# A change to a kernel

A Trainium2 kernel in Tile for eight cores. Each change is traced through the code before it is run; then its result is given, and at the end why.

## The reference

~~~python
import math
import jax, jax.numpy as jnp
from jax import lax
import numpy as np
D_MODEL = 1024
BATCH = 1
SEQ = 256
DEPTH = 2
CONV_WIDTH = D_MODEL // 2
CONV_HEAD_DIM = 64
N_CONV_HEADS = CONV_WIDTH // CONV_HEAD_DIM
CONV_K = 3
SSM_WIDTH = D_MODEL - CONV_WIDTH
SSM_GROUP = 16
SSM_GROUPS = SSM_WIDTH // SSM_GROUP
SSM_STATE = 64
MIX_WIDTH = CONV_WIDTH + SSM_WIDTH
IN_COLS = 3 * CONV_WIDTH + SSM_WIDTH
D_FF = ((8 * D_MODEL // 3 + 127) // 128) * 128
PLE_DIM = 256
EPS = 1e-6
DT_MIN = 1e-3
DT_MAX = 1e-1
kernel_name = "hymba_style_conv_s5_macaron_trunk"
def rmsnorm(x, g):
    xf = x.astype(jnp.float32)
    xf = xf * lax.rsqrt(jnp.mean(xf * xf, axis=-1, keepdims=True) + EPS)
    return (xf * g.astype(jnp.float32)).astype(x.dtype)
def swiglu(u, w_gate, w_up, w_down):
    return (jax.nn.silu(u @ w_gate) * (u @ w_up)) @ w_down
def short_conv_group(z_b, z_c, z_v, conv_w, conv_b):
    v = z_c * z_v
    rhs = conv_w.astype(v.dtype)[:, None, :]
    y = lax.conv_general_dilated(
        v, rhs, window_strides=(1,), padding=[(CONV_K - 1, 0)],
        dimension_numbers=("NWC", "WIO", "NWC"), feature_group_count=CONV_WIDTH)
    return z_b * (y + conv_b.astype(v.dtype))
def s5_group(u_s, A_re, A_im, B_re, B_im, C_re, C_im, D, log_dt, glu_w, glu_b):
    f32 = jnp.float32
    bsz, L, _ = u_s.shape
    u = u_s.astype(f32).reshape(bsz, L, SSM_GROUPS, SSM_GROUP)
    ar, ai = A_re.astype(f32), A_im.astype(f32)
    dt = jnp.exp(log_dt.astype(f32))[:, None]
    mag = jnp.exp(ar * dt)
    ph = ai * dt
    lb_re, lb_im = mag * jnp.cos(ph), mag * jnp.sin(ph)
    nr, ni = lb_re - 1.0, lb_im
    den = ar * ar + ai * ai
    f_re = (nr * ar + ni * ai) / den
    f_im = (ni * ar - nr * ai) / den
    br, bi = B_re.astype(f32), B_im.astype(f32)
    bb_re = f_re[..., None] * br - f_im[..., None] * bi
    bb_im = f_re[..., None] * bi + f_im[..., None] * br
    bu_re = jnp.einsum("blgh,gph->blgp", u, bb_re)
    bu_im = jnp.einsum("blgh,gph->blgp", u, bb_im)
    a_re = jnp.broadcast_to(lb_re[None, None], (1, L, SSM_GROUPS, SSM_STATE))
    a_im = jnp.broadcast_to(lb_im[None, None], (1, L, SSM_GROUPS, SSM_STATE))
    def combine(e1, e2):
        a1r, a1i, b1r, b1i = e1
        a2r, a2i, b2r, b2i = e2
        return (a1r * a2r - a1i * a2i,
                a1r * a2i + a1i * a2r,
                a2r * b1r - a2i * b1i + b2r,
                a2r * b1i + a2i * b1r + b2i)
    _, _, h_re, h_im = lax.associative_scan(combine, (a_re, a_im, bu_re, bu_im), axis=1)
    y = (jnp.einsum("blgp,ghp->blgh", h_re, C_re.astype(f32))
         - jnp.einsum("blgp,ghp->blgh", h_im, C_im.astype(f32))
         + D.astype(f32) * u)
    y = y.reshape(bsz, L, SSM_WIDTH)
    zg = jax.nn.gelu(y)
    out = zg * jax.nn.sigmoid(zg @ glu_w.astype(f32) + glu_b.astype(f32))
    return out.astype(u_s.dtype)
def setup_float32(seed: int = 0) -> dict:
    key = jax.random.key(0)
    ks = iter(jax.random.split(key, 40))
    nrm = lambda shape, s: jax.random.normal(next(ks), shape, jnp.float32) * s
    gain = lambda shape: 1.0 + nrm(shape, 0.02)
    n = jnp.arange(SSM_STATE, dtype=jnp.float32)
    log_dt = jax.random.uniform(next(ks), (DEPTH, SSM_GROUPS), jnp.float32,
                                math.log(DT_MIN), math.log(DT_MAX))
    return {
        "x": nrm((BATCH, SEQ, D_MODEL), 1.0),
        "p": nrm((DEPTH, BATCH, SEQ, PLE_DIM), 1.0),
        "ffn1_norm": gain((DEPTH, D_MODEL)),
        "ffn1_w_gate": nrm((DEPTH, D_MODEL, D_FF), D_MODEL ** -0.5),
        "ffn1_w_up": nrm((DEPTH, D_MODEL, D_FF), D_MODEL ** -0.5),
        "ffn1_w_down": nrm((DEPTH, D_FF, D_MODEL), D_FF ** -0.5),
        "mix_norm": gain((DEPTH, D_MODEL)),
        "w_in": nrm((DEPTH, D_MODEL, IN_COLS), D_MODEL ** -0.5),
        "conv_w": nrm((DEPTH, CONV_K, CONV_WIDTH), CONV_K ** -0.5),
        "conv_b": nrm((DEPTH, CONV_WIDTH), 0.02),
        "ssm_A_re": -0.5 + nrm((DEPTH, SSM_GROUPS, SSM_STATE), 0.01),
        "ssm_A_im": math.pi * n + nrm((DEPTH, SSM_GROUPS, SSM_STATE), 0.01),
        "ssm_B_re": nrm((DEPTH, SSM_GROUPS, SSM_STATE, SSM_GROUP), (2 * SSM_GROUP) ** -0.5),
        "ssm_B_im": nrm((DEPTH, SSM_GROUPS, SSM_STATE, SSM_GROUP), (2 * SSM_GROUP) ** -0.5),
        "ssm_C_re": nrm((DEPTH, SSM_GROUPS, SSM_GROUP, SSM_STATE), (2 * SSM_STATE) ** -0.5),
        "ssm_C_im": nrm((DEPTH, SSM_GROUPS, SSM_GROUP, SSM_STATE), (2 * SSM_STATE) ** -0.5),
        "ssm_D": nrm((DEPTH, SSM_GROUPS, SSM_GROUP), 1.0),
        "ssm_log_dt": log_dt,
        "glu_w": nrm((DEPTH, SSM_WIDTH, SSM_WIDTH), SSM_WIDTH ** -0.5),
        "glu_b": nrm((DEPTH, SSM_WIDTH), 0.02),
        "conv_out_norm": gain((DEPTH, CONV_WIDTH)),
        "ssm_out_norm": gain((DEPTH, SSM_WIDTH)),
        "w_out": nrm((DEPTH, MIX_WIDTH, D_MODEL), MIX_WIDTH ** -0.5),
        "ffn2_norm": gain((DEPTH, D_MODEL)),
        "ffn2_w_gate": nrm((DEPTH, D_MODEL, D_FF), D_MODEL ** -0.5),
        "ffn2_w_up": nrm((DEPTH, D_MODEL, D_FF), D_MODEL ** -0.5),
        "ffn2_w_down": nrm((DEPTH, D_FF, D_MODEL), D_FF ** -0.5),
        "ple_norm": gain((DEPTH, D_MODEL)),
        "ple_w_gate": nrm((DEPTH, D_MODEL, D_MODEL), D_MODEL ** -0.5),
        "ple_w_proj": nrm((DEPTH, PLE_DIM, D_MODEL), PLE_DIM ** -0.5),
        "final_norm": gain((D_MODEL,)),
    }
def reference_float32(x, p, ffn1_norm, ffn1_w_gate, ffn1_w_up, ffn1_w_down, mix_norm, w_in,
              conv_w, conv_b, ssm_A_re, ssm_A_im, ssm_B_re, ssm_B_im, ssm_C_re, ssm_C_im,
              ssm_D, ssm_log_dt, glu_w, glu_b, conv_out_norm, ssm_out_norm, w_out,
              ffn2_norm, ffn2_w_gate, ffn2_w_up, ffn2_w_down, ple_norm, ple_w_gate,
              ple_w_proj, final_norm):
    h = x
    for i in range(DEPTH):
        h = h + 0.5 * swiglu(rmsnorm(h, ffn1_norm[i]), ffn1_w_gate[i], ffn1_w_up[i], ffn1_w_down[i])
        z = rmsnorm(h, mix_norm[i]) @ w_in[i]
        z_b = z[..., :CONV_WIDTH]
        z_c = z[..., CONV_WIDTH:2 * CONV_WIDTH]
        z_v = z[..., 2 * CONV_WIDTH:3 * CONV_WIDTH]
        z_s = z[..., 3 * CONV_WIDTH:]
        y_a = short_conv_group(z_b, z_c, z_v, conv_w[i], conv_b[i])
        y_s = s5_group(z_s, ssm_A_re[i], ssm_A_im[i], ssm_B_re[i], ssm_B_im[i],
                       ssm_C_re[i], ssm_C_im[i], ssm_D[i], ssm_log_dt[i], glu_w[i], glu_b[i])
        y = jnp.concatenate([rmsnorm(y_a, conv_out_norm[i]), rmsnorm(y_s, ssm_out_norm[i])], axis=-1)
        h = h + y @ w_out[i]
        h = h + 0.5 * swiglu(rmsnorm(h, ffn2_norm[i]), ffn2_w_gate[i], ffn2_w_up[i], ffn2_w_down[i])
        gate = jax.nn.sigmoid(rmsnorm(h, ple_norm[i]) @ ple_w_gate[i])
        h = h + (p[i] @ ple_w_proj[i]) * gate
    return rmsnorm(h, final_norm)
_drawn_inputs = setup_float32
def setup_float32(seed=0):
    import zlib
    import numpy as np
    out = dict(_drawn_inputs(seed))
    spreads = {}
    factors = {'ffn1_norm': 4.585,
     'conv_b': 4.423,
     'ssm_A_re': 200.0,
     'glu_b': 8.0,
     'conv_out_norm': 19.386,
     'ssm_out_norm': 18.548,
     'ffn2_norm': 7.444,
     'ple_norm': 200.0,
     'final_norm': 21.328,
     'ssm_A_im': 29.952,
     'ssm_B_re': 40.648,
     'ssm_B_im': 41.416,
     'ssm_C_re': 40.936,
     'ssm_C_im': 41.152,
     'ssm_log_dt': 33.232}
    for name, (base, spread) in spreads.items():
        noise = np.random.default_rng([zlib.crc32(name.encode()), seed]).standard_normal(out[name].shape)
        drawn = base * np.exp(spread * noise) if base else spread * noise
        out[name] = __import__('jax').numpy.asarray(drawn.astype(out[name].dtype))
    for name, factor in factors.items():
        out[name] = (out[name] * factor).astype(out[name].dtype)
    return out
def setup_inputs():
    return {k: jnp.asarray(v).astype(jnp.bfloat16) for k, v in setup_float32(0).items()}
def reference(**inputs):
    out = reference_float32(**{k: v.astype(jnp.float32) for k, v in inputs.items()})
    return jax.tree.map(lambda v: v.astype(jnp.bfloat16), out)
~~~

## The kernel

This version passes the check below. Parts that the changes do not touch are left out, as marked.

~~~python
import math
from concourse import mybir
import concourse.bass as bass
BF = mybir.dt.bfloat16
F32 = mybir.dt.float32
I32 = mybir.dt.int32
ALU = mybir.AluOpType
ACTF = mybir.ActivationFunctionType
GROUPS = [list(range(8))]
NG = 2
T = 256
TG = T // NG
L = TG // 8
NC = TG // 4
EPS = 1e-6
RT = 3.8930613786490805e37
RC = -0.3125 * math.sqrt(RT)
RK = RC * math.sqrt(1024.0)
RM = RC * math.sqrt(512.0)
CORES = ("core_a", "core_b", "hbm")
def input_shard_spec():
    col = (None, None, CORES)
    return {
        "ffn1_w_gate": col, "ffn1_w_up": col, "ffn1_w_down": (None, CORES, None),
        "ffn2_w_gate": col, "ffn2_w_up": col, "ffn2_w_down": (None, CORES, None),
        "ssm_A_re": (None, CORES, None), "ssm_A_im": (None, CORES, None),
        "ssm_B_re": (None, CORES, None, None), "ssm_B_im": (None, CORES, None, None),
        "ssm_C_re": (None, CORES, None, None), "ssm_C_im": (None, CORES, None, None),
        "ssm_D": (None, CORES, None), "ssm_log_dt": (None, CORES),
        "conv_w": (None, None, CORES), "conv_b": (None, CORES),
    }
def bc(ap, axis, n):
    a = ap.unsqueeze(axis)
    shape = list(a.shape)
    shape[axis] = n
    return a.to_broadcast(shape)
class View:
    def __init__(self, root, shape, ops, dtype):
        self.root, self.shape, self.ops, self.dtype = root, tuple(shape), ops, dtype
    def _with(self, shape, op, dtype=None):
        return View(self.root, shape, self.ops + (op,), dtype or self.dtype)
    def __getitem__(self, ix):
        ix = ix if isinstance(ix, tuple) else (ix,)
        shape = []
        for n, j in enumerate(self.shape):
            if n >= len(ix):
                shape.append(j)
            elif isinstance(ix[n], slice):
                shape.append(len(range(*ix[n].indices(j))))
        return self._with(shape, lambda a: a[ix])
    def rearrange(self, pat, **sizes):
        left, right = [[t for t in x.replace("(", " ( ").replace(")", " ) ").split()] for x in pat.split("->")]
        def groups(toks):
            res, cur = [], None
            for t in toks:
                if t == "(":
                    cur = []
                elif t == ")":
                    res.append(cur)
                    cur = None
                elif cur is not None:
                    cur.append(t)
                else:
                    res.append([t])
            return res
        sz = dict(sizes)
        for names, n in zip(groups(left), self.shape):
            known = 1
            for x in names:
                known *= sz.get(x, 1)
            for x in names:
                if x not in sz:
                    sz[x] = n // known
        shape = []
        for names in groups(right):
            n = 1
            for x in names:
                n *= sz[x]
            shape.append(n)
        return self._with(shape, lambda a: a.rearrange(pat, **sizes))
    def unsqueeze(self, axis):
        shape = list(self.shape)
        shape.insert(axis, 1)
        return self._with(shape, lambda a: a.unsqueeze(axis))
    def to_broadcast(self, shape):
        return self._with(shape, lambda a: a.to_broadcast(shape))
    def bitcast(self, dt):
        return self._with(self.shape, lambda a: a.bitcast(dt), dt)
    def get(self):
        a = self.root.get()
        for op in self.ops:
            a = op(a)
        return a
class Root:
    def __init__(self, make, name, tag, bufs):
        self.make, self.name, self.tag, self.bufs, self.tile = make, name, tag, bufs, None
    def get(self):
        if self.tile is None:
            self.tile = self.make()
        return self.tile
class Pool:
    def __init__(self, pool, name, bufs):
        self.pool, self.name, self.bufs, self.count = pool, name, bufs, 0
    def tile(self, shape, dt, name, tag=None):
        self.count += 1
        kw = {"tag": tag} if tag else {}
        root = Root(lambda: self.pool.tile(shape, dt, name=name, **kw), "%s.%s.%d" % (self.name, name, self.count),
                    self.name + "." + (tag or name), self.bufs)
        return View(root, shape, (), dt)
class Fixed:
    def __init__(self, tile, name):
        self.t, self.name, self.tag, self.bufs = tile, name, "fixed." + name, 1
    def get(self):
        return self.t
def real(x):
    return x.get() if isinstance(x, View) else x
class Planner:
    class Eng:
        def __init__(self, plan, name, real):
            self.plan, self.name, self.real = plan, name, real
        def __getattr__(self, op):
            real = getattr(self.real, op)
            def call(*a, **k):
                self.plan.add(self.name, op, real, a, k)
            return call
    def __init__(self):
        self.tasks = []
        self.writers, self.readers, self.avail = {}, {}, {}
        self.last_pe = None
        self.filler, self.fill_time, self.pe_end = None, 0.115, 14.0
    @staticmethod
    def free(ap):
        n = 1
        for d in list(ap.shape)[1:]:
            n *= d
        return n
    def brk(self):
        self.last_pe = None
    def new_task(self, eng):
        t = dict(i=len(self.tasks), eng=eng, dur=0.0, lat=0.13, fns=[], deps=set(), tiles={}, at=0.0)
        self.tasks.append(t)
        return t
    def touch(self, t, outs_, ins_):
        for ap in ins_:
            n = ap.root.name
            t["tiles"][n] = ap.root
            t["deps"].update(self.writers.get(n, ()))
            t["at"] = max(t["at"], self.avail.get(n, 0.0))
            self.readers.setdefault(n, set()).add(t["i"])
        for ap in outs_:
            n = ap.root.name
            t["tiles"][n] = ap.root
            t["deps"].update(self.readers.get(n, ()))
            if t["eng"] == "PE":
                t["deps"].update(self.writers.get(n, ()))
            self.writers.setdefault(n, set()).add(t["i"])
        t["deps"].discard(t["i"])
    def add(self, eng, op, fn, a, k):
        aps = [x for x in list(a) + list(k.values()) if isinstance(x, View)]
        out = k["out"] if "out" in k else a[0]
        ins_ = [x for x in aps if x is not out]
        if eng == "PE":
            key = out.root.name
            if self.last_pe is None or self.last_pe[0] != key:
                self.last_pe = (key, self.new_task("PE"))
            t = self.last_pe[1]
            n = self.free(a[2] if op == "matmul" else out)
            t["dur"] += max(0.028, n / 2200.0)
            t["lat"] = 0.2
        else:
            t = self.new_task(eng)
            n = max(self.free(x) for x in [out] + ins_[:1])
            if eng == "V":
                half = op == "tensor_tensor" and all(x.dtype == BF for x in [out] + ins_)
                t["dur"] = 0.07 + n / (1920.0 if half else 960.0)
            else:
                t["dur"] = 0.095 + n / 1300.0
        self.touch(t, [out], ins_)
        t["fns"].append(lambda: fn(*[real(x) for x in a], **{q: real(x) for q, x in k.items()}))
    def special(self, eng, dur, lat, outs_, ins_, fn):
        t = self.new_task(eng)
        t["dur"], t["lat"] = dur, lat
        self.touch(t, outs_, ins_)
        t["fns"].append(fn)
    def run(self, t0):
# ... lines 186 to 195 left out
            for n in t["tiles"]:
# ... lines 197 to 202 left out
        while cand:
# ... lines 204 to 208 left out
                for n, tl in t["tiles"].items():
# ... lines 210 to 226 left out
            for n, tl in t["tiles"].items():
# ... lines 228 to 231 left out
            if t["eng"] == "PE" and self.filler:
                for _ in range(int((st - self.pe_end) * 0.7 / self.fill_time)):
                    self.filler()
                self.pe_end = end
            for f in t["fns"]:
                f()
            for n, tl in t["tiles"].items():
                left[n] -= 1
                if left[n] == 0:
# ... lines 241 to 247 left out
def kernel(tc, ins, outs):
    nc = tc.nc
    out = outs[0]
    V, S, P, PE, SP = nc.vector, nc.scalar, nc.gpsimd, nc.tensor, nc.sync
    pid = SP.partition_id()
    from contextlib import ExitStack
    with ExitStack() as es:
        cst = es.enter_context(tc.sbuf_pool(name="cst", bufs=1))
        wff = es.enter_context(tc.sbuf_pool(name="wff", bufs=2))
        wmx = es.enter_context(tc.sbuf_pool(name="wmx", bufs=2))
        act = es.enter_context(tc.sbuf_pool(name="act", bufs=2))
        prep = es.enter_context(tc.sbuf_pool(name="prep", bufs=1))
        mm = es.enter_context(tc.psum_pool(name="mm", bufs=3))
        sm = es.enter_context(tc.psum_pool(name="sm", bufs=1))
        rp = Pool(es.enter_context(tc.psum_pool(name="rp", bufs=2)), "rp", 2)
        smr = sm
        sm = Pool(sm, "sm", 1)
        mm = Pool(mm, "mm", 3)
        AVAIL = {}
        xrow = cst.tile([32, 1024], BF, name="xrow")
        for g in range(NG):
            SP.dma_start(out=xrow[g * L:(g + 1) * L, :], in_=ins["x"][0, bass.ds(pid * L + g * TG, L), :])
        g1row = cst.tile([8, 128], BF, name="g1row")
        SP.dma_start(out=g1row[:], in_=ins["ffn1_norm"][0, :].rearrange("(k p) -> k p", p=128))
        ident = cst.tile([128, 128], BF, name="ident")
# ... lines 273 to 275 left out
        ones = cst.tile([128, 128], BF, name="ones")
        V.memset(ones[:], 1.0)
        rowsA = prep.tile([32, 128], BF, name="rowsA")
        V.memset(rowsA[:], 0.0)
        vt = {}
        clk = [13.2]
        def arrives(t, nbytes):
            clk[0] += nbytes / 330e3
            AVAIL[id(t)] = clk[0] + 1.7
        SSM = {}
        def load_ssm(E, l):
            rowsS = prep.tile([4, 128], BF, name="rowsS%d" % l)
            Bt = prep.tile([128, 2, 2, 16], BF, name="Bt%d" % l)
            Cn = prep.tile([64, 2, 64], BF, name="Cn%d" % l)
            E.dma_start(out=rowsS[0:2, :], in_=ins["ssm_A_re"][l].rearrange("(s g) p -> s (g p)", g=2))
            E.dma_start(out=rowsS[2:4, :], in_=ins["ssm_A_im"][l].rearrange("(s g) p -> s (g p)", g=2))
            for i, nm in enumerate(("ssm_B_re", "ssm_B_im")):
                E.dma_start(out=Bt[:, i], in_=ins[nm][l].rearrange("(s g) p h -> (g p) s h", g=2))
            for i, nm in enumerate(("ssm_C_re", "ssm_C_im")):
                E.dma_start(out=Cn[:, i], in_=ins[nm][l].rearrange("g h p -> (g h) p"))
            if l == 0:
                AVAIL.update({id(rowsS): 13.2, id(Bt): 14.2, id(Cn): 15.2})
            else:
                arrives(Bt, 500000)
                AVAIL.update({id(x): clk[0] + 2 for x in (rowsS, Bt, Cn)})
            SSM[l] = (rowsS, Bt, Cn)
        ldt = prep.tile([4, 2], BF, name="ldt")
        ldtb = prep.tile([4, 2, 64], BF, name="ldtb")
        P.dma_start(out=ldt[:], in_=ins["ssm_log_dt"][:, :].rearrange("l (s g) -> (l s) g", g=2))
        load_ssm(P, 0)
        AVAIL[id(ldt)] = 12.9
# ... lines 307 to 312 left out
        def load_ffn(l, nm):
            wg = wff.tile([128, 8, 352], BF, name="wg")
            wu = wff.tile([128, 8, 352], BF, name="wu")
            wd = wff.tile([128, 3, 1024], BF, name="wd")
            sg = ins[nm + "_w_gate"][l].rearrange("(k p) f -> p k f", p=128)
            su = ins[nm + "_w_up"][l].rearrange("(k p) f -> p k f", p=128)
            sd = ins[nm + "_w_down"][l]
            for w, src in ((wg, sg), (wu, su)):
                for k in range(0, 8, 4):
                    for pa, pb in ((0, 43), (43, 86), (86, 128)):
                        SP.dma_start(out=w[pa:pb, k:k + 4, :], in_=src[pa:pb, k:k + 4, :])
            for c in range(0, 1024, 512):
                for k in range(2):
                    SP.dma_start(out=wd[:, k, c:c + 512], in_=sd[k * 128:(k + 1) * 128, c:c + 512])
                SP.dma_start(out=wd[0:96, 2, c:c + 512], in_=sd[256:352, c:c + 512])
            arrives(wg, 1024 * 352 * 2)
            arrives(wu, 1024 * 352 * 2)
            arrives(wd, 1024 * 352 * 2)
            Wd[(l, nm)] = (wg, wu, wd)
        load_ffn(0, "ffn1")
        rowsB = prep.tile([128, 128], BF, name="rowsB")
        V.memset(rowsB[:], 0.0)
        RB = {}
        r = 0
        for nm in ("ffn1_norm", "ffn2_norm", "ple_norm"):
            SP.dma_start(out=rowsB[r:r + 16, :], in_=ins[nm][:, :].rearrange("l (k p) -> (l k) p", p=128))
            RB[nm] = r
            r += 16
        SP.dma_start(out=rowsB[r:r + 8, :], in_=ins["final_norm"][:].rearrange("(k p) -> k p", p=128))
        RB["final"] = r
        r += 8
        SP.dma_start(out=rowsB[r:r + 16, 0:64], in_=ins["conv_out_norm"][:, :].rearrange("l (k p) -> (l k) p", p=64))
        SP.dma_start(out=rowsB[r:r + 16, 64:128], in_=ins["ssm_out_norm"][:, :].rearrange("l (k p) -> (l k) p", p=64))
        RB["mixn"] = r
        r += 16
        AVAIL[id(rowsB)] = clk[0] + 4
        def load_mix(l):
            win = wmx.tile([128, 8, 4, 64], BF, name="win")
            for dj, sj in enumerate((3, 1, 0, 2)):
                for k in (0, 4):
                    SP.dma_start(out=win[:, k:k + 4, dj, :],
                                 in_=ins["w_in"][l, k * 128:k * 128 + 512, bass.ds(pid * 64 + sj * 512, 64)].rearrange(
                                     "(k p) c -> p k c", p=128))
            glu = wmx.tile([128, 8, 512], BF, name="glu")
            gsrc = ins["glu_w"][l].rearrange("(r p) n -> p r n", p=64)
            for rr in range(0, 8, 2):
                SP.dma_start(out=glu[64:128, rr:rr + 2, :], in_=gsrc[:, rr:rr + 2, :])
            gb = wmx.tile([128, 512], BF, name="gb")
            V.memset(gb[64:128], 0.0)
            SP.dma_start(out=gb[64:65, :], in_=ins["glu_b"][l:l + 1, :])
            wo = wmx.tile([128, 8, 1024], BF, name="wo", tag="big")
            for rr in range(8):
                for b in range(2):
                    SP.dma_start(out=wo[b * 64:(b + 1) * 64, rr, :],
                                 in_=ins["w_out"][l, b * 512 + rr * 64:b * 512 + rr * 64 + 64, :])
            arrives(win, 2 * 1024 * 256 * 2)
            arrives(glu, 512 * 512 * 2)
            arrives(wo, 1024 * 1024 * 2)
            Wd[(l, "mix")] = (win, glu, gb, wo)
        def load_ple(l):
            wpg = wmx.tile([128, 8, 1024], BF, name="wpg", tag="big")
# ... lines 374 to 377 left out
            wpp = wmx.tile([128, 2, 1024], BF, name="wpp")
# ... lines 379 to 385 left out
        prow = prep.tile([64, 256], BF, name="prow")
        for g in range(NG):
            SP.dma_start(out=prow[g * 2 * L:(g + 1) * 2 * L, :], in_=ins["p"][:, 0, bass.ds(pid * L + g * TG, L), :])
        AVAIL[id(prow)] = clk[0] + 5
        load_mix(0)
        load_ffn(0, "ffn2")
        load_ssm(SP, 1)
        load_ple(0)
        load_ffn(1, "ffn1")
# ... lines 395 to 397 left out
        ones2 = cst.tile([128, 128], BF, name="ones2")
# ... lines 399 to 401 left out
        e0 = cst.tile([128, 32], BF, name="e0")
        V.memset(e0[64:128], 0.0)
        V.memset(e0[64:65, :], 2.0)
        halfpi = cst.tile([128, 1], F32, name="halfpi")
        V.memset(halfpi[:], math.pi / 2)
        epsr = cst.tile([128, 32], BF, name="epsr")
        epsm = cst.tile([128, 32], BF, name="epsm")
# ... lines 409 to 415 left out
        CE = [cst.tile([128, 2, 5, 2, 64], BF, name="CE%d" % l) for l in range(2)]
        BE = [prep.tile([128, 2, 4, 2, 64], BF, name="BE%d" % l) for l in range(2)]
        WB = [[cst.tile([64, 4, 2, 128], BF, name="WB%d%d" % (l, q_)) for q_ in range(2)] for l in range(2)]
        KW = [cst.tile([64, 4, 64], BF, name="KW%d" % l) for l in range(2)]
        CW = [cst.tile([128, 3, 64], BF, name="CW%d" % l) for l in range(2)]
        V.memset(CE[0][:], 0.0)
        V.memset(BE[0][:], 0.0)
        nidx = cst.tile([128, 8], F32, name="nidx")
# ... lines 424 to 426 left out
        for g in range(NG):
            for l in range(2):
                v = cst.tile([128, TG + 2], BF, name="v%d_%d" % (g, l))
                V.memset(v[64:128, 0:2], 0.0)
                vt[(l, g)] = v
        dumm = cst.tile([1, 1], F32, name="dumm")
        V.memset(dumm[:], 0.0)
        dumo = cst.tile([1, 1], F32, name="dumo")
        zeros = cst.tile([128, 256], BF, name="zeros")
        V.memset(zeros[:], 0.0)
        W0 = cst.tile([128, 1], F32, name="W0")
        V.memset(W0[:], 0.0)
        ci = prep.tile([128, 65], F32, name="ci")
        P.iota(ci[:], [[1, 65]], base=0, channel_multiplier=0, allow_small_or_imprecise_dtypes=True)
        plan = Planner()
        V, S, PE = (plan.Eng(plan, n, e) for n, e in (("V", V), ("S", S), ("PE", PE)))
        names = {}
        def wrap(t, shape, dt):
            names[id(t)] = len(names)
            v = View(Fixed(t, "fix%d" % len(names)), shape, (), dt)
            if id(t) in AVAIL:
                plan.avail[v.root.name] = AVAIL[id(t)]
            return v
        def wrapa(t):
            return wrap(t, [int(x) for x in t.shape], t.dtype)
        ident, ones, ones2, e0, halfpi, epsr, epsm, zeros, nidx, W0, dumm, dumo, xrow, g1row, rowsA, rowsB, prow, ldt, ldtb = [
            wrapa(t) for t in (ident, ones, ones2, e0, halfpi, epsr, epsm, zeros, nidx, W0, dumm, dumo, xrow, g1row, rowsA, rowsB, prow, ldt, ldtb)]
        CE, BE, KW, CW = [[wrapa(t) for t in x] for x in (CE, BE, KW, CW)]
        WB = [[wrapa(t) for t in x] for x in WB]
        Wd = {q: tuple(wrapa(t) for t in x) for q, x in Wd.items()}
        SSM = {q: tuple(wrapa(t) for t in x) for q, x in SSM.items()}
# ... lines 458 to 460 left out
        bank = smr.tile([128, 512], F32, name="bank")
        SS = [View(Fixed(bank[:, g * L:(g + 1) * L], "ss%d" % g), (128, L), (), F32) for g in range(NG)]
        h = []
        pt = sm.tile([128, 8, 32], BF, name="tp", tag="yc")
        for k in range(8):
            PE.transpose(pt[:, k, :], xrow[:, k * 128:(k + 1) * 128], ident[0:32, 0:32])
        tg1 = sm.tile([128, 8], BF, name="tg1", tag="yp")
        PE.transpose(tg1[:], g1row[:], ident[0:8, 0:8])
        for g in range(NG):
            hg = cst.tile([128, 8, L], F32, name="h%d" % g)
            V.tensor_copy(hg[:], pt[:, :, g * L:(g + 1) * L])
            h.append(hg)
        g1 = cst.tile([128, 8], F32, name="g1")
        V.tensor_copy(g1[:], tg1[:])
        def xchg(dst, src, stream, lat, **kw):
            def issue():
                with tc.collective(replica_groups=GROUPS, shared_outs=[real(dst)], sems=1, stream=stream) as cc:
                    n = cc.remote_dma_broadcast_einops(real(dst), real(src), remote_sem=cc.sems[0], **kw)
                    cc.wait_inc(cc.sems[0], n, acquire=[real(dst)])
            plan.special("P", 0.1, lat, [dst], [src], issue)
        def rsqrt(ss, shape):
            y = act.tile(shape, F32, name="ny")
            V.tensor_scalar(y[:].bitcast(I32), ss.bitcast(I32), 1, 0x3FFFFFFF, ALU.logical_shift_right, ALU.bitwise_xor)
            t = act.tile(shape, F32, name="nx")
            V.scalar_tensor_tensor(t[:], y[:], RT, ss, ALU.mult, ALU.mult)
            V.tensor_tensor(t[:], t[:], y[:], ALU.mult)
            a = act.tile(shape, F32, name="na")
            V.scalar_tensor_tensor(a[:], t[:], -4.2, t[:], ALU.add, ALU.mult)
            V.scalar_tensor_tensor(a[:], a[:], 7.0, t[:], ALU.add, ALU.mult)
            r = act.tile(shape, F32, name="nr")
            V.scalar_tensor_tensor(r[:], a[:], -7.0, y[:], ALU.add, ALU.mult)
            return r
        def rstd_of(g, sq, lhs, eps):
            ss = SS[g]
            plan.brk()
            PE.matmul(ss[:], lhs[:], eps[:, 0:L], start=True, stop=False)
            for k in range(8):
                PE.matmul(ss[:], lhs[:], sq[:, k, :], start=False, stop=(k == 7))
            return rsqrt(ss[:], [128, L])
        def gained(g, gn):
            xg = act.tile([128, 8, L], BF, name="xg%d" % g)
            V.tensor_tensor(xg[:], h[g][:], bc(gn, 2, L), ALU.mult)
            return xg
        def squares(g, eng=None):
            sq = act.tile([128, 8, L], BF, name="sq")
            if eng is None:
                S.activation(sq[:], h[g][:], ACTF.Square)
            else:
                eng.tensor_tensor(sq[:], h[g][:], h[g][:], ALU.mult)
            return sq
        GT = {}
        def gather_x(g, gn, eng=None):
            xg = gained(g, gn)
            X = act.tile([128, 8, 8, L], BF, name="X%d" % g)
            xchg(X[:], xg[:], "g%d" % g, 1.6, repeat="R p k i -> S p R k i")
            GT[g] = [X, None, squares(g, eng)]
        def gather_ss(g):
            GT[g][2] = rstd_of(g, GT[g][2], ones, epsr)
        def gather_rs(g):
            RS = act.tile([128, 8, L], F32, name="RS%d" % g)
            xchg(RS[:], GT[g][2][:], "r%d" % g, 1.5, repeat="R p i -> S p R i")
            GT[g][1] = RS
        def ffn(l, nm, g, first=False):
            wg, wu, wd = Wd[(l, nm)]
            X = GT[g][0]
            hid, gus = [], []
            def gate_up(m):
                mp = 128 if m < 2 else 96
                gu = mm.tile([128, 2, TG], F32, name="mm")
                for i, w in enumerate((wg, wu)):
                    for k in range(8):
                        PE.matmul(gu[0:mp, i, :], w[:, k, m * 128:m * 128 + mp], X[:, :, k, :],
                                  start=(k == 0), stop=(k == 7))
                gus.append(gu)
            def evac(m):
                mp = 128 if m < 2 else 96
                RSf = bc(GT[g][1][:].rearrange("p r i -> p (r i)"), 1, 2)
                gs = act.tile([128, 2, TG], BF, name="gs")
                V.scalar_tensor_tensor(gs[0:mp], gus[m][0:mp], RK, RSf[0:mp], ALU.mult, ALU.mult)
                sl = act.tile([128, TG], BF, name="sl")
                S.activation(sl[0:mp], gs[0:mp, 0], ACTF.Silu)
                hd = act.tile([128, TG], BF, name="hd%d_%d" % (g, m))
                V.tensor_tensor(hd[0:mp], gs[0:mp, 1], sl[0:mp], ALU.mult)
                hid.append(hd)
                return sl
            for m in range(3):
                gate_up(m)
                evac(m)
            part = cst.tile([128, 8, 8, L], BF, name="part%d" % g, tag="part%d" % g)
            MB = 256 // TG
            for m2 in range(8 // MB):
                dn = mm.tile([128, MB, TG], F32, name="mm")
                for i in range(MB):
                    m = m2 * MB + i
                    for k in range(3):
                        kp = 128 if k < 2 else 96
                        PE.matmul(dn[:, i, :], wd[0:kp, k, m * 128:(m + 1) * 128], hid[k][0:kp, :],
                                  start=(k == 0), stop=(k == 2))
                dst = part[:, :, MB * m2:MB * m2 + MB, :].rearrange("p s m i -> p m s i")
                srcv = dn[:].rearrange("p m (s i) -> p m s i", s=8)
                if m2 % 2 == 0:
                    V.tensor_copy(dst, srcv)
                else:
                    S.activation(dst, srcv, ACTF.Copy)
            rv = cst.tile([128, 8, 8, L], BF, name="rv%d" % g, tag="rv%d" % g)
            xchg(rv[:], part[:], "g%d" % g, 1.6, rearrange="R p S k i -> S p R k i")
            GT[g] = [rv]
        def ffn_reduce(g):
            rv = GT[g][0]
            rd = rp.tile([128, 8, L], F32, name="rd", tag="rd")
            for r_ in range(8):
                PE.matmul(rd[:].rearrange("p k i -> p (k i)"), ident[:], rv[:, r_].rearrange("p k i -> p (k i)"),
                          start=(r_ == 0), stop=(r_ == 7))
            V.scalar_tensor_tensor(h[g][:], rd[:], 0.5, h[g][:], ALU.mult, ALU.add)
# ... lines 575 to 579 left out
        parA = cst.tile([128, 32], F32, name="parA")
        parB = cst.tile([128, 128], F32, name="parB")
        def gain(nm, l=0):
            if nm == "mix_norm":
                return parA[:, 8 * l:8 * l + 8]
            return parB[:, RB[nm] + 8 * l:RB[nm] + 8 * l + 8]
        MAGIC = 12582912.0
        C1, C2 = 6.28125, 2 * math.pi - 6.28125
        ROT = {}
        def cmul(E, outr, outi, xr, xi, yr, yi, ta, tb):
            E.tensor_tensor(ta, xr, yr, ALU.mult)
            E.tensor_tensor(tb, xi, yi, ALU.mult)
            E.tensor_tensor(outr, ta, tb, ALU.subtract)
            E.tensor_tensor(ta, xr, yi, ALU.mult)
            E.tensor_tensor(tb, xi, yr, ALU.mult)
            E.tensor_tensor(outi, ta, tb, ALU.add)
        def prep_layer(l):
            rowsS, Bt, Cn = SSM[l]
            def pt_(shape, nm, dt=F32):
                return prep.tile(shape, dt, name="%s_%d" % (nm, l))
            tps = sm.tile([128, 8], BF, name="tps", tag="yp")
            PE.transpose(tps[:, 0:4], rowsS[0:4, :], ident[0:4, 0:4])
            parS = pt_([128, 4], "parS")
            V.tensor_copy(parS[:], tps[:, 0:4])
            ar, ai = parS[:, 0:2], parS[:, 2:4]
            a1 = pt_([128, 2], "a1")
# ... lines 606 to 608 left out
            def reduce_angle(x, shape, nm):
                t = pt_(shape, nm + "t")
                V.tensor_scalar(t[:], x[:], 1.0 / (2 * math.pi), MAGIC, ALU.mult, ALU.add)
                V.tensor_scalar(t[:], t[:], MAGIC, None, ALU.subtract)
                r_ = pt_(shape, nm + "r")
                V.scalar_tensor_tensor(r_[:], t[:], -C1, x[:], ALU.mult, ALU.add)
                V.scalar_tensor_tensor(r_[:], t[:], -C2, r_[:], ALU.mult, ALU.add)
                V.tensor_scalar(r_[:], r_[:], 3.1415925, -3.1415925, ALU.min, ALU.max)
                return r_
            def sincos(r_, shape, nm):
                sn = pt_(shape, nm + "s")
                S.activation(sn[:], r_[:], ACTF.Sin)
                ab = pt_(shape, nm + "a")
                V.scalar_tensor_tensor(ab[:], r_[:], -1.0, r_[:], ALU.mult, ALU.max)
                cs = pt_(shape, nm + "c")
                S.activation(cs[:], ab[:], ACTF.Sin, scale=-1.0, bias=halfpi[:, 0:1])
                return sn, cs
# ... lines 626 to 672 left out
            BL = pt_([128, 2, 4, 2, 16], "BL")
            CL = pt_([128, 2, 5, 2, 16], "CL")
# ... lines 675 to 686 left out
            for s in range(2):
                tb_ = sm.tile([64, 4, 2, 128], BF, name="tp", tag="yc")
# ... lines 689 to 691 left out
                if s == 0:
                    V.tensor_copy(WB[l][s][:], tb_[:])
                else:
                    S.activation(WB[l][s][:], tb_[:], ACTF.Copy)
            if l == 0:
                tpa = sm.tile([128, 32], BF, name="tpa", tag="yp")
                PE.transpose(tpa[:], rowsA[:], ident[0:32, 0:32])
                V.tensor_copy(parA[:], tpa[:])
            for t in range(3):
                c = 16 + l * 3 + t
                V.tensor_scalar(CW[l][64:128, t, :], ident[64:128, 64:128], parA[64:128, c:c + 1], None, ALU.mult)
            ang = pt_([128, 2, 65], "ang")
            V.tensor_tensor(ang[:], bc(phn[:, 3], 2, 65), bc(ci[:], 1, 2), ALU.mult)
            angr = reduce_angle(ang, [128, 2, 65], "an")
            ROT[l] = sincos(angr, [128, 2, 65], "rot")
            rt = cst.tile([128, 2, 2, NC + 1], F32, name="rt%d" % l)
# ... lines 708 to 711 left out
            tpc = sm.tile([128, 64], BF, name="tpc", tag="yp")
            PE.transpose(tpc[:], Cn[:].rearrange("p i c -> p (i c)"), ident[0:64, 0:64])
            tpcv = tpc[:].rearrange("p (a g h) -> p a g h", a=2, g=2)
            for gh in range(2):
                for i in range(2):
# ... lines 717 to 725 left out
            kp = rp.tile([64, 4, 64], F32, name="rd", tag="rd")
# ... lines 727 to 732 left out
            V.scalar_tensor_tensor(KW[l][:, 0, :], ident[0:64, 0:64], parA[0:64, 24 + l:25 + l],
                                   kp[:, 0, :], ALU.mult, ALU.add)
            V.tensor_copy(KW[l][:, 1:4, :], kp[:, 1:4, :])
        V.tensor_copy(ldtb[:], bc(ldt[:], 2, 64))
        tpd = sm.tile([128, 8], BF, name="tps", tag="yp")
        PE.transpose(tpd[:, 0:4], ldtb[:].rearrange("a g p -> a (g p)"), ident[0:4, 0:4])
        dtt = prep.tile([128, 4], F32, name="dtt")
        S.activation(dtt[:], tpd[:, 0:4], ACTF.Exp)
        S.activation(dumo[:], dtt[0:1, 0:1], ACTF.Silu)
        prep_layer(0)
        pT = cst.tile([128, 2, NG, 2, L], BF, name="pT")
        def late_params():
            tpb = sm.tile([128, 128], BF, name="tpb", tag="yp")
            PE.transpose(tpb[:], rowsB[:], ident[:])
            V.tensor_copy(parB[:], tpb[:])
            tpp = sm.tile([128, 2, 64], BF, name="tp", tag="yc")
            for k in range(2):
                PE.transpose(tpp[:, k, :], prow[:, k * 128:(k + 1) * 128], ident[0:64, 0:64])
            V.tensor_copy(pT[:].rearrange("p k g l t -> p k (g l t)"), tpp[:])
        ylast = {}
        def mix(l, g):
            X, RS, _ = GT[g]
            win, glu, gb, wo = Wd[(l, "mix")]
            z = mm.tile([128, 2, TG], F32, name="mm")
# ... lines 757 to 760 left out
            u = act.tile([128, TG], BF, name="u")
            zv = act.tile([128, TG], BF, name="zv")
# ... lines 763 to 765 left out
            Sp = rp.tile([128, 2, 2, NC], F32, name="rd", tag="rd")
# ... lines 767 to 773 left out
            p1 = act.tile([128, 2, 2, NC], F32, name="p1")
            p2 = act.tile([128, 2, 2, NC], F32, name="p2")
            V.tensor_tensor(p1[:], Sp[:], bc(ctab[:, :, c0 + 1:c0 + NC + 1], 1, 2), ALU.mult)
            V.tensor_tensor(p2[:], Sp[:], bc(stab[:, :, c0 + 1:c0 + NC + 1], 1, 2), ALU.mult)
            W = act.tile([128, 2, 2, NC + 1], F32, name="W")
# ... lines 779 to 784 left out
            ys = act.tile([128, 2, 2, NC + 1], F32, name="ys%d" % g)
# ... lines 786 to 789 left out
            q1 = act.tile([128, 2, 2, NC], F32, name="q1")
            q2 = act.tile([128, 2, 2, NC], F32, name="q2")
# ... lines 792 to 794 left out
            Xs = act.tile([128, 2, 2, NC], BF, name="Xs")
# ... lines 796 to 798 left out
            if g > 0:
                S.activation(v[64:128, 0:2], vt[(l, g - 1)][64:128, TG:TG + 2], ACTF.Copy)
            V.tensor_tensor(v[64:128, 2:TG + 2], zv[64:128], u[64:128], ALU.mult)
            yc = sm.tile([128, TG], F32, name="yc")
            for t in range(3):
                PE.matmul(yc[0:64], CW[l][64:128, t, :], v[64:128, t:t + TG], start=(t == 0), stop=(t == 2))
            Y = act.tile([128, 8, L], BF, name="Y")
            Yf = Y[:].rearrange("p s i -> p (s i)")
            V.scalar_tensor_tensor(Yf[0:64], yc[0:64], parA[0:64, 22 + l:23 + l], zv[0:64], ALU.add, ALU.mult)
            yp = sm.tile([128, TG], F32, name="yp")
            ypv = yp[:].rearrange("p (c j) -> p c j", j=4)
            uc = u[:].rearrange("p (c j) -> p c j", j=4)
            for lag in range(4):
# ... lines 812 to 819 left out
            gs2 = act.tile([128, TG], F32, name="gs2")
# ... lines 821 to 824 left out
            Gt = act.tile([128, 8, L], BF, name="Gt%d" % g)
            xchg(Gt[:], Y[:], "g%d" % g, 1.5, rearrange="R p S i -> S p R i")
            q = rp.tile([128, 4, L], F32, name="rd", tag="rd")
# ... lines 828 to 831 left out
            tq = act.tile([128, 4, L], F32, name="tq")
            S.activation(tq[:], q[:], ACTF.Tanh, scale=0.25)
            Z = act.tile([128, 8, L], BF, name="Z")
            sq = act.tile([128, 8, L], BF, name="sq")
# ... lines 836 to 839 left out
            Zg = act.tile([128, 8, L], F32, name="hg")
            V.tensor_tensor(Zg[:], Z[:], bc(gain("mixn", l), 2, L), ALU.mult)
            rs = rstd_of(g, sq, ones2, epsm)
            Zn = act.tile([128, 8, L], BF, name="Zn")
            V.scalar_tensor_tensor(Zn[:], Zg[:], RM, bc(rs[:], 1, 8), ALU.mult, ALU.mult)
            o = rp.tile([128, 8, L], F32, name="rd", tag="rd")
# ... lines 846 to 849 left out
        PJ = {}
        def ple_proj(l, g):
            wpg, wpp = Wd[(l, "ple")]
            pj = sm.tile([128, 8, L], F32, name="yp")
            for m in range(8):
                for k in range(2):
                    PE.matmul(pj[:, m, :], wpp[:, k, m * 128:(m + 1) * 128], pT[:, k, g, l, :],
                              start=(k == 0), stop=(k == 1))
            pjs = act.tile([128, 8, L], F32, name="pjs%d" % g)
            S.activation(pjs[:], pj[:], ACTF.Copy, scale=0.5)
            PJ[g] = pjs
        def ple(l, g):
# ... lines 862 to 864 left out
            o = rp.tile([128, 8, L], F32, name="rd", tag="rd")
# ... lines 866 to 871 left out
            tg = act.tile([128, 8, L], F32, name="tg")
# ... lines 873 to 876 left out
        def final(g):
            xf = gained(g, gain("final"))
            sq = squares(g)
            po = sm.tile([L, 8, 128], BF, name="tp", tag="yc")
# ... lines 881 to 888 left out
            rs2 = act.tile([L, 1], F32, name="rs2")
            V.tensor_scalar(rs2[:], rs[:], RK, None, ALU.mult)
            ot = act.tile([L, 1024], BF, name="ot")
            V.tensor_scalar(ot[:, 0:512], po[:, 0:4].rearrange("p k c -> p (k c)"), rs2[:, 0:1], None, ALU.mult)
            S.activation(ot[:, 512:1024], po[:, 4:8].rearrange("p k c -> p (k c)"), ACTF.Copy, scale=rs2[:, 0:1])
            fin = wmx.tile([L, 8, 1024], BF, name="fin", tag="big")
# ... lines 895 to 926 left out
        plan.filler = lambda: rpe.matmul(bank[:, 256:512], idr, zr, start=True, stop=True)
# ... lines 928 to 930 left out
~~~

## The check

Each version is built for the chip and then run in the instruction-level simulator with its race detector on. The run must end, and the outputs must be finite and agree with the reference within bounds. A version can fail by a data race, a semaphore race, a deadlock, NaN or inf, wrong values, a read of memory that it has not written, or a refusal by the build. The simulator fills memory that was never written with NaN and refuses most reads of bytes that still belong to an earlier tile. Tile gives a tile its slot at its first write; tiles of one tag take their slots in the order in which the code first writes them, while other ready work may be reordered; a deadlock over slots is found when the kernel is built. The race detector takes semaphore waits and drains, with what follows from them, as order. Queue order serves between TensorE's matmuls and transposes, except in the row-tile case below; on another engine it does not order a compute instruction's write after an earlier compute instruction's read, whatever the distance. It also counts as data races, when nothing orders them, two engines on one PSUM bank and 32-partition quadrant, reads included; two matmuls from different row tiles of one tiling mode into one bank and quadrant; and two Pool instructions in which different Q7 cores both read or both write the same 16 partitions, the cores being counted from each operand's start partition. A wait on an engine's compute instruction covers its earlier compute instructions. Most reads of SBUF or PSUM bytes last written under another tensor's name are refused, padding included.

## Change 1, to the kernel above

~~~diff
--- before.py
+++ after.py
@@ -35,10 +35,13 @@
     shape[axis] = n
     return a.to_broadcast(shape)
 class View:
-    def __init__(self, root, shape, ops, dtype):
+    def __init__(self, root, shape, ops, dtype, dep=None):
         self.root, self.shape, self.ops, self.dtype = root, tuple(shape), ops, dtype
+        self.dep = dep or root.name
     def _with(self, shape, op, dtype=None):
-        return View(self.root, shape, self.ops + (op,), dtype or self.dtype)
+        return View(self.root, shape, self.ops + (op,), dtype or self.dtype, self.dep)
+    def part(self, name):
+        return View(self.root, self.shape, self.ops, self.dtype, self.dep + "." + name)
     def __getitem__(self, ix):
         ix = ix if isinstance(ix, tuple) else (ix,)
         shape = []
@@ -142,14 +145,14 @@
         return t
     def touch(self, t, outs_, ins_):
         for ap in ins_:
-            n = ap.root.name
-            t["tiles"][n] = ap.root
+            n = ap.dep
+            t["tiles"][ap.root.name] = ap.root
             t["deps"].update(self.writers.get(n, ()))
             t["at"] = max(t["at"], self.avail.get(n, 0.0))
             self.readers.setdefault(n, set()).add(t["i"])
         for ap in outs_:
-            n = ap.root.name
-            t["tiles"][n] = ap.root
+            n = ap.dep
+            t["tiles"][ap.root.name] = ap.root
             t["deps"].update(self.readers.get(n, ()))
             if t["eng"] == "PE":
                 t["deps"].update(self.writers.get(n, ()))
@@ -160,7 +163,7 @@
         out = k["out"] if "out" in k else a[0]
         ins_ = [x for x in aps if x is not out]
         if eng == "PE":
-            key = out.root.name
+            key = out.dep
             if self.last_pe is None or self.last_pe[0] != key:
                 self.last_pe = (key, self.new_task("PE"))
             t = self.last_pe[1]
@@ -230,7 +233,7 @@
                     pool.remove(min(pool))
                     held.add(n)
             if t["eng"] == "PE" and self.filler:
-                for _ in range(int((st - self.pe_end) * 0.7 / self.fill_time)):
+                for _ in range(int((st - self.pe_end) * (0.3 if st < 20.0 else 0.6) / self.fill_time)):
                     self.filler()
                 self.pe_end = end
             for f in t["fns"]:
@@ -257,12 +260,12 @@
         wmx = es.enter_context(tc.sbuf_pool(name="wmx", bufs=2))
         act = es.enter_context(tc.sbuf_pool(name="act", bufs=2))
         prep = es.enter_context(tc.sbuf_pool(name="prep", bufs=1))
-        mm = es.enter_context(tc.psum_pool(name="mm", bufs=3))
+        mm = es.enter_context(tc.psum_pool(name="mm", bufs=4))
         sm = es.enter_context(tc.psum_pool(name="sm", bufs=1))
         rp = Pool(es.enter_context(tc.psum_pool(name="rp", bufs=2)), "rp", 2)
         smr = sm
         sm = Pool(sm, "sm", 1)
-        mm = Pool(mm, "mm", 3)
+        mm = Pool(mm, "mm", 4)
         AVAIL = {}
         xrow = cst.tile([32, 1024], BF, name="xrow")
         for g in range(NG):
@@ -280,8 +283,8 @@
         vt = {}
         clk = [13.2]
         def arrives(t, nbytes):
-            clk[0] += nbytes / 330e3
-            AVAIL[id(t)] = clk[0] + 1.7
+            clk[0] += nbytes / 315e3
+            AVAIL[id(t)] = clk[0] + 2.0
         SSM = {}
         def load_ssm(E, l):
             rowsS = prep.tile([4, 128], BF, name="rowsS%d" % l)
@@ -330,6 +333,7 @@
             arrives(wd, 1024 * 352 * 2)
             Wd[(l, nm)] = (wg, wu, wd)
         load_ffn(0, "ffn1")
+        clk[0] += 1.5
         rowsB = prep.tile([128, 128], BF, name="rowsB")
         V.memset(rowsB[:], 0.0)
         RB = {}
@@ -345,7 +349,8 @@
         SP.dma_start(out=rowsB[r:r + 16, 64:128], in_=ins["ssm_out_norm"][:, :].rearrange("l (k p) -> (l k) p", p=64))
         RB["mixn"] = r
         r += 16
-        AVAIL[id(rowsB)] = clk[0] + 4
+        clk[0] += 1.2
+        AVAIL[id(rowsB)] = clk[0] + 2.5
         def load_mix(l):
             win = wmx.tile([128, 8, 4, 64], BF, name="win")
             for dj, sj in enumerate((3, 1, 0, 2)):
@@ -361,10 +366,11 @@
             V.memset(gb[64:128], 0.0)
             SP.dma_start(out=gb[64:65, :], in_=ins["glu_b"][l:l + 1, :])
             wo = wmx.tile([128, 8, 1024], BF, name="wo", tag="big")
-            for rr in range(8):
+            for rr in range(0, 8, 2):
                 for b in range(2):
-                    SP.dma_start(out=wo[b * 64:(b + 1) * 64, rr, :],
-                                 in_=ins["w_out"][l, b * 512 + rr * 64:b * 512 + rr * 64 + 64, :])
+                    osrc = ins["w_out"][l, b * 512 + rr * 64:b * 512 + rr * 64 + 128, :].rearrange("(r p) n -> p r n", p=64)
+                    for c in range(0, 1024, 512):
+                        SP.dma_start(out=wo[b * 64:(b + 1) * 64, rr:rr + 2, c:c + 512], in_=osrc[:, :, c:c + 512])
             arrives(win, 2 * 1024 * 256 * 2)
             arrives(glu, 512 * 512 * 2)
             arrives(wo, 1024 * 1024 * 2)
@@ -386,7 +392,8 @@
         prow = prep.tile([64, 256], BF, name="prow")
         for g in range(NG):
             SP.dma_start(out=prow[g * 2 * L:(g + 1) * 2 * L, :], in_=ins["p"][:, 0, bass.ds(pid * L + g * TG, L), :])
-        AVAIL[id(prow)] = clk[0] + 5
+        clk[0] += 1.0
+        AVAIL[id(prow)] = clk[0] + 3
         load_mix(0)
         load_ffn(0, "ffn2")
         load_ssm(SP, 1)
@@ -464,7 +471,7 @@
         pt = sm.tile([128, 8, 32], BF, name="tp", tag="yc")
         for k in range(8):
             PE.transpose(pt[:, k, :], xrow[:, k * 128:(k + 1) * 128], ident[0:32, 0:32])
-        tg1 = sm.tile([128, 8], BF, name="tg1", tag="yp")
+        tg1 = rp.tile([128, 8], BF, name="tg1", tag="rd")
         PE.transpose(tg1[:], g1row[:], ident[0:8, 0:8])
         for g in range(NG):
             hg = cst.tile([128, 8, L], F32, name="h%d" % g)
@@ -547,17 +554,16 @@
                 gate_up(m)
                 evac(m)
             part = cst.tile([128, 8, 8, L], BF, name="part%d" % g, tag="part%d" % g)
-            MB = 256 // TG
-            for m2 in range(8 // MB):
-                dn = mm.tile([128, MB, TG], F32, name="mm")
-                for i in range(MB):
-                    m = m2 * MB + i
-                    for k in range(3):
-                        kp = 128 if k < 2 else 96
-                        PE.matmul(dn[:, i, :], wd[0:kp, k, m * 128:(m + 1) * 128], hid[k][0:kp, :],
-                                  start=(k == 0), stop=(k == 2))
-                dst = part[:, :, MB * m2:MB * m2 + MB, :].rearrange("p s m i -> p m s i")
-                srcv = dn[:].rearrange("p m (s i) -> p m s i", s=8)
+            dn = [mm.tile([128, 4, TG], F32, name="mm") for _ in range(2)]
+            for k in range(3):
+                kp = 128 if k < 2 else 96
+                for m in range(8):
+                    PE.matmul(dn[m // 4][:, m % 4, :], wd[0:kp, k, m * 128:(m + 1) * 128], hid[k][0:kp, :],
+                              start=(k == 0 and m % 4 == 0), stop=(k == 2), skip_group_check=True)
+                plan.brk()
+            for m2 in range(4):
+                dst = part[:, :, 2 * m2:2 * m2 + 2, :].rearrange("p s m i -> p m s i")
+                srcv = dn[m2 // 2][:, 2 * (m2 % 2):2 * (m2 % 2) + 2].rearrange("p m (s i) -> p m s i", s=8)
                 if m2 % 2 == 0:
                     V.tensor_copy(dst, srcv)
                 else:
@@ -597,7 +603,7 @@
             rowsS, Bt, Cn = SSM[l]
             def pt_(shape, nm, dt=F32):
                 return prep.tile(shape, dt, name="%s_%d" % (nm, l))
-            tps = sm.tile([128, 8], BF, name="tps", tag="yp")
+            tps = rp.tile([128, 8], BF, name="tps", tag="rd")
             PE.transpose(tps[:, 0:4], rowsS[0:4, :], ident[0:4, 0:4])
             parS = pt_([128, 4], "parS")
             V.tensor_copy(parS[:], tps[:, 0:4])
@@ -694,7 +700,7 @@
                 else:
                     S.activation(WB[l][s][:], tb_[:], ACTF.Copy)
             if l == 0:
-                tpa = sm.tile([128, 32], BF, name="tpa", tag="yp")
+                tpa = rp.tile([128, 32], BF, name="tpa", tag="rd")
                 PE.transpose(tpa[:], rowsA[:], ident[0:32, 0:32])
                 V.tensor_copy(parA[:], tpa[:])
             for t in range(3):
@@ -709,7 +715,7 @@
             for s in range(2):
                 S.activation(rt[:, :, s, 1:], mag[:, 3, s:s + 1].unsqueeze(1).to_broadcast([128, 2, NC]), ACTF.Copy)
             ROT[("rho", l)] = rt
-            tpc = sm.tile([128, 64], BF, name="tpc", tag="yp")
+            tpc = rp.tile([128, 64], BF, name="tpc", tag="rd")
             PE.transpose(tpc[:], Cn[:].rearrange("p i c -> p (i c)"), ident[0:64, 0:64])
             tpcv = tpc[:].rearrange("p (a g h) -> p a g h", a=2, g=2)
             for gh in range(2):
@@ -734,7 +740,7 @@
                                    kp[:, 0, :], ALU.mult, ALU.add)
             V.tensor_copy(KW[l][:, 1:4, :], kp[:, 1:4, :])
         V.tensor_copy(ldtb[:], bc(ldt[:], 2, 64))
-        tpd = sm.tile([128, 8], BF, name="tps", tag="yp")
+        tpd = rp.tile([128, 8], BF, name="tps", tag="rd")
         PE.transpose(tpd[:, 0:4], ldtb[:].rearrange("a g p -> a (g p)"), ident[0:4, 0:4])
         dtt = prep.tile([128, 4], F32, name="dtt")
         S.activation(dtt[:], tpd[:, 0:4], ACTF.Exp)
@@ -742,7 +748,7 @@
         prep_layer(0)
         pT = cst.tile([128, 2, NG, 2, L], BF, name="pT")
         def late_params():
-            tpb = sm.tile([128, 128], BF, name="tpb", tag="yp")
+            tpb = rp.tile([128, 128], BF, name="tpb", tag="rd")
             PE.transpose(tpb[:], rowsB[:], ident[:])
             V.tensor_copy(parB[:], tpb[:])
             tpp = sm.tile([128, 2, 64], BF, name="tp", tag="yc")
@@ -799,13 +805,13 @@
             if g > 0:
                 S.activation(v[64:128, 0:2], vt[(l, g - 1)][64:128, TG:TG + 2], ACTF.Copy)
             V.tensor_tensor(v[64:128, 2:TG + 2], zv[64:128], u[64:128], ALU.mult)
-            yc = sm.tile([128, TG], F32, name="yc")
+            yy = sm.tile([128, TG], F32, name="yy", tag="yc")
+            yc, yp = yy.part("c"), yy.part("p")
             for t in range(3):
                 PE.matmul(yc[0:64], CW[l][64:128, t, :], v[64:128, t:t + TG], start=(t == 0), stop=(t == 2))
             Y = act.tile([128, 8, L], BF, name="Y")
             Yf = Y[:].rearrange("p s i -> p (s i)")
             V.scalar_tensor_tensor(Yf[0:64], yc[0:64], parA[0:64, 22 + l:23 + l], zv[0:64], ALU.add, ALU.mult)
-            yp = sm.tile([128, TG], F32, name="yp")
             ypv = yp[:].rearrange("p (c j) -> p c j", j=4)
             uc = u[:].rearrange("p (c j) -> p c j", j=4)
             for lag in range(4):
@@ -850,7 +856,7 @@
         PJ = {}
         def ple_proj(l, g):
             wpg, wpp = Wd[(l, "ple")]
-            pj = sm.tile([128, 8, L], F32, name="yp")
+            pj = rp.tile([128, 8, L], F32, name="pj", tag="rd")
             for m in range(8):
                 for k in range(2):
                     PE.matmul(pj[:, m, :], wpp[:, k, m * 128:(m + 1) * 128], pT[:, k, g, l, :],
~~~

### Trace

1. The diff, hunk by hunk.
   - `View` gains `dep` and `part(name)`.
   - `touch` and the PE key in `add` use `dep`; `t["tiles"]` stays keyed by `ap.root.name`.
   - The filler factor becomes 0.3 or 0.6.
   - PSUM pool `mm` goes from 3 to 4 bufs, at the pool and in its `Pool` mirror.
   - `arrives`, `clk` and `AVAIL` figures change.
   - `wo` is loaded by two-row, half-width DMAs.
   - `tg1`, both `tps`, `tpa`, `tpc` and `tpb` move from `sm` tag `yp` to `rp` tag `rd`.
   - `ffn` down projection: two `[128, 4, TG]` tiles, k outermost, one start per tile, `skip_group_check=True`.
   - `mix`: `yc` and `yp` become parts of one tile `yy`, tag `yc`.
   - `pj` moves to `rd`.

2. PSUM space. Before: `mm` 3, `sm` tags `yc`, `yp`, `bank` 3, `rp` 2, total 8. After: `mm` 4, `sm` tags `yc` and `bank` 2, `rp` 2, total 8. Each printed use of tag `yp` is renamed, `pj` (whose default tag was `yp`) included. The new `dn` is 4 x 128 x 4 = 2048 bytes, exactly one bank. `yy` is 512 bytes. Parts of `mix`, `ple` and `final` are unseen, but no printed `yp` allocation remains, so eight banks fit.

3. `dep` plumbing. `self.dep = dep or root.name` gives every ordinary view the old key, and `_with` hands `self.dep` on, so slices, rearranges and bitcasts keep it. `plan.avail` is filled under `v.root.name`, and wrapped constants never call `part`, so lookups match. Slot accounting (`left[n]`) still uses root names, so `yy` is freed only after all tasks of both parts. That also closes an early release of the bank.

4. `wo`. For rr=0, b=0, c=0: source rows 0..127 seen as `(r p) n -> p r n` with p=64 give `[64, 2, 1024]`, cut to `[64, 2, 512]`; the destination `wo[0:64, 0:2, 0:512]` has the same shape. Row index r=1 is rows 64..127, which the old loop put at rr=1. Middle, rr=4, b=1, c=512: rows 768..895 go to `wo[64:128, 4:6, 512:1024]`. Last, rr=6, b=1: rows 896..1023 go to slots 6 and 7. All bytes are covered once, with partitions in dim 0.

5. Down projection, written bits. Does `start=(k == 0 and m % 4 == 0)` leave m%4 = 1..3 adding to stale data? At k=0, m=0 the matmul writes 128 partitions of `dn[0]`, columns 0..127, with start. The Trainium skill's PSUM page states that such a matmul clears the bits of the whole 2 KiB bank on every quadrant it writes, and that a matmul without the flag overwrites where the bit is clear. So m=1, 2, 3 overwrite columns 128..511 and set the bits. At m=4 the same happens in `dn[1]`. At k=1 and k=2 no start occurs and all eight blocks add. For k=2, `kp=96` cuts only the contraction; the output still has 128 partitions. The sums equal the old ones.

6. Can the planner reorder those pieces? The keys go dn0, dn1, then `plan.brk()`, giving six PE tasks. `touch` adds `self.writers.get(n)` to a PE task's deps, so dn0's k=1 task follows its k=0 task, and k=2 follows both. Each k waits for its own `hid[k]`. The copies depend on all writers, so they follow k=2. The filler writes `bank[:, 256:512]`, another bank, and runs only between tasks; an `SS` sum is nine matmuls in one task, so the changed filler count cannot split it. A negative count gives an empty range.

7. Evacuation. m2=0 reads `dn[0][:, 0:2]` on V, m2=1 reads `dn[0][:, 2:4]` on S: two engines now read one bank, which the PSUM page counts as a collision even for reads. Both are accesses to one Tile tensor, and Tile's bank tracking serializes any same-bank pair of two engines within a tensor, so a semaphore lands between them. The index map is right: m2=3 reads `dn[1][:, 2:4]`, blocks 6 and 7, into `part[:, :, 6:8, :]`.

8. `mm` slots. One `ffn` group wants three `gu` and two `dn` against four slots. First writes come in the order gu0, gu1, gu2, dn0, dn1 if code order holds. gu0 is free once its `gs` is made, which `hid[0]` needs anyway, and gu1 needs nothing from `dn`, so dn1 gets a slot. The slot choice in `run` is left out; no cycle shows in the printed code.

9. `yy`. Conv writes `yc[0:64]`, quadrants 0 and 1, from operands at partitions 64:128. The `yp` matmuls are left out. Printed evidence puts them at 64:128: `win` order (3, 1, 0, 2) puts the SSM input in `u[0:64]`, `KW` has 64 rows, `Yf[0:64]` takes the conv half, and `glu` sits at 64:128. Then the two parts have different quadrants: the conv's start clears only quadrants 0 and 1, and the other part's starts cannot touch its bits. Matmuls from different row tiles also meet no common bank-quadrant pair, which is what the check counts. V reading `yc[0:64]` while PE writes `yp` is serialized by Tile, or is harmless by quadrant.

10. Does splitting `dep` hide a true dependency? Reads of `yc` are keyed `.c` and reads of `yp` `.p`, and no printed code reads `yy` whole. The bytes are disjoint under step 9, so each reader still follows its own writers. Conv's three matmuls are consecutive with one key, so they form one task.

11. `rd` users. The moved transposes each write what their reader takes (`tps[:, 0:4]`, `tpa` 32 columns, `tpb` 128): no unwritten column is read, and even counts suit the 2-byte transpose. `pj` keeps its per-m start with both k adjacent, so a later start clears bits of finished sums only. Is there a hold-and-wait between `yc` and `rd`? `yy` can wait on `Sp` in `rd`; the printed `rd` holders need only a copy or an `h` update to leave, none needing `yc`. That stays open only for the unseen lines.

12. Weighing. No printed line gives a failure. The riskiest new access is the interleaved accumulation in `dn`, closed by the single start per bank with PE tasks chained through `self.writers`; the second is `yy`, which rests on disjoint quadrants. Remaining doubt lies in the left-out `yp` and `run` lines. The forecast is a pass.

Verdict before the run: it passes the check (chance of passing: 86 in 100).

### Result

The version passed the check.

## Why change 1 passed

A near version gave wrong values:

~~~text
AssertionError: relative error 9.958234e-01 > 2e-2
assert 0.9958233886730192 < 0.02
~~~

From that version to this one:

~~~diff
--- before.py
+++ after.py
@@ -560,5 +560,5 @@
                 for m in range(8):
                     PE.matmul(dn[m // 4][:, m % 4, :], wd[0:kp, k, m * 128:(m + 1) * 128], hid[k][0:kp, :],
-                              start=(k == 0), stop=(k == 2), skip_group_check=True)
+                              start=(k == 0 and m % 4 == 0), stop=(k == 2), skip_group_check=True)
                 plan.brk()
             for m2 in range(4):
~~~

The rule comes from the PSUM page: a matmul with start clears the written bits of its whole 2 KiB bank on the quadrants it writes, and one without start overwrites where the bit is clear. Each `dn` tile is `[128, 4, TG]`, 4 x 128 x 4 = 2048 bytes, so four blocks share one bank, and with `k` outermost their sums stay open together.

`start=(k == 0 and m % 4 == 0)` starts once per bank. At k=0, m=0 clears the bits; m=1 to 3 find theirs clear, overwrite and set them. At k=1 and k=2 every block adds. The planner keeps the order: a PE task depends on `self.writers.get(n, ())`.

The near version differs only in `start=(k == 0)`. There m=1, 2 and 3 each clear the bits again, leaving only block 3's set. At k=1, blocks 0 to 2 overwrite their k=0 sums, and likewise 4 to 6: six of eight blocks lose 128 of the 352 hidden rows. The run reported finite wrong values, `0.9958233886730192 < 0.02` failing. The size of that error is not derived here. The before kernel also started per block, but finished all three `k` of a block before the next `m`, so a later start cleared only bits of finished sums.

On a chip. No chip run of this version is shown, and a pass in the simulator leaves that open.

The trace in hindsight. Step 5 decided it, with step 6 for the order of tasks. Step 11 has a false phrase: "the printed `rd` holders need only a copy or an `h` update to leave". `Sp` leaves through two V multiplies into `p1` and `p2`, `q` through an `ACTF.Tanh` activation, and `kp` through a `scalar_tensor_tensor` with `ident` and `parA` besides a copy; `tpd` leaves through an `ACTF.Exp` activation. None of these reads `yc`, so the conclusion stands for the printed readers; those of `tpc` and of both `o` tiles are left out.

Steps 8, 9 and 11 rested partly on left-out lines of `run` and `mix`. Step 9's placing of `yp` at partitions 64:128 is inferred. The pass settles that the build found no slot deadlock and that the simulator reported no conflict in `yy`; it does not show that placement.

To carry over. When a matmul loop is reordered so that several accumulation groups are open in one PSUM bank and the same quadrants, check that only the first matmul issued there has start (or, on trn2, that the region is memset to 0 first and no matmul has start), and that the groups use disjoint columns.
